# A change to a kernel

A Trainium2 kernel in raw Bass. Each change is traced through the code before it is run; then its result is given, and at the end why.

## The inputs

From the reference program:

~~~python
D_MODEL = 1024
BATCH = 1
SEQ = 512
DEPTH = 1
MEM_LEN = 256
CONV_W = 512
CONV_WIDTH = 3
ATT_HEADS = 8
ATT_DH = 64
ATT_W = ATT_HEADS * ATT_DH
MOBA_BLOCK = 256
MOBA_TOPK = 3
Q_CHUNK = 16
MEM_HEADS = 4
MEM_DH = 128
MEM_W = MEM_HEADS * MEM_DH
NUM_BUCKETS = 32
MAX_EXACT = NUM_BUCKETS // 2
MAX_DISTANCE = 1024
D_FF = 2816
FFN_CONV_WIDTH = 3
N_BRANCHES = 3
RMS_EPS = 1e-6
NEG = -1e30
IN_SPLITS = [CONV_W, CONV_W, CONV_W, ATT_W, ATT_W, ATT_W, MEM_W, D_MODEL, D_MODEL, D_MODEL]
IN_COLS = sum(IN_SPLITS)
IN_OFFSETS = list(np.cumsum(IN_SPLITS)[:-1])
HG_HEADS = 4
HG_DK = 128
HG_DV = 128
HG_WIDTH = HG_HEADS * HG_DV
SA_HEADS = 4
SA_DH = 64
SA_WIDTH = SA_HEADS * SA_DH
MEM_DH_2 = 64
MEM_WIDTH = MEM_HEADS * MEM_DH_2
MIX_WIDTH = HG_WIDTH + SA_WIDTH + MEM_WIDTH
IDX_HEADS = 8
IDX_DH = 64
TOPK_MAX = 256
N_MEM = 256
D_FF_2 = -(-8 * D_MODEL // (3 * 256)) * 256
CHUNK = 64
Q_BLOCK = 128
EPS = 1e-6
IN_WIDTH = sum(IN_SIZES)
f32 = jnp.float32
def setup_inputs(seed=0):
    out = dict(first_inputs(seed))
    for name, value in second_inputs(seed + 1).items():
        if name != "x":
            out[name + "_2"] = value
    return out
def setup_inputs(seed=0):
    import zlib
    import numpy as np
    out = dict(_drawn_inputs(seed))
    spreads = {}
    factors = {'g_mem': 7.573,
     'b_gate': 8.0,
     'ffn_conv_b': 5.857,
     'norm_mix_2': 6.531,
     'norm_mem_2': 41.967,
     'norm_ffn_2': 16.492,
     'hg_out_gain_2': 21.643,
     'sa_q_gain_2': 141.559,
     'sa_k_gain_2': 97.483,
     'mem_q_gain_2': 37.76,
     'mem_k_gain_2': 46.289}
    for name, (base, spread) in spreads.items():
        noise = np.random.default_rng([zlib.crc32(name.encode()), seed]).standard_normal(out[name].shape)
        drawn = base * np.exp(spread * noise) if base else spread * noise
        out[name] = __import__('jax').numpy.asarray(drawn.astype(out[name].dtype))
    for name, factor in factors.items():
        out[name] = (out[name] * factor).astype(out[name].dtype)
    return out
~~~

## The kernel

This version passes the check below. Parts that the changes do not touch are left out, as marked.

~~~python
import math
from contextlib import ExitStack
import numpy as np
import concourse.bass as bass
from concourse import mybir
F32 = mybir.dt.float32
F32R = mybir.dt.float32r
U8 = mybir.dt.uint8
ACT = mybir.ActivationFunctionType
ALU = mybir.AluOpType
AX = mybir.AxisListType
P = 128
D = 1024
KT = D // P
S = 512
# ... lines 16 to 69 left out
LOWS = [("mem", KT), ("x", KT), ("turn_mem", 4), ("turn_att", 4), ("conv", 4), ("merged", KT), ("ffn", KT),
        ("mem_2", KT), ("x_2", KT), ("turn_mix", KT), ("ffn_2", KT)]
# ... lines 72 to 76 left out
NORM_SUMS = {"mix": 8, "ffn": 16, "down": 32, "x_2": 40, "ffn_2": 52}
IW_SCALE = IDXH ** -0.5 * 64 ** -0.5
class Slot:
    def __init__(self, bank, before, ready, load, per=0, ready_per=0):
        self.bank, self.before, self.ready, self.load = bank, before, ready, load
        self.per, self.ready_per = per, ready_per
def plan_banks():
# ... lines 84 to 97 left out
    def loop(name, banks, times, ends, loads):
        own = [b for c, b in enumerate(banks) if c not in ends]
        for c, b in enumerate(banks):
            if c in ends:
                slot[name, c] = Slot(b, used[b] + banks[:c].count(b), ends[c] + 1, ends[c], banks.count(b), loads)
            else:
                earlier = [x for e, x in enumerate(banks[:c]) if e not in ends].count(b)
                slot[name, c] = Slot(b, used[b] + banks[:c].count(b), told[b] + earlier + 1, None, banks.count(b),
                                     own.count(b))
# ... lines 107 to 140 left out
    norm("ffn")
# ... lines 142 to 146 left out
    norm("x_2")
# ... lines 148 to 171 left out
    norm("ffn_2")
# ... lines 173 to 175 left out
class Chain:
    def __init__(self, engine, sem):
        self.engine, self.sem, self.n, self.add = engine, sem, 0, 0
    def __call__(self, ins):
        ins.then_inc(self.sem, 1)
        self.n += 1
        self.engine.wait_ge(self.sem, self.n + self.add)
    def enter(self, i, per):
        self.start, self.per, self.add = self.n, per, i * per
    def leave(self, times):
        assert self.n - self.start == self.per, (self.n - self.start, self.per)
        self.n += self.per * (times - 1)
        self.add = 0
def build(nc, A, out):
    slot = plan_banks()
    ctx = ExitStack()
    with ctx:
# ... lines 193 to 205 left out
        diag = at("diag", 102 * K, [TT, P])
# ... lines 207 to 209 left out
        ident = at("ident", small + 2816, [P])
        ones = at("ones", small + 3328, [P])
        st = at("st", small + 3840, [6, 16])
# ... lines 213 to 301 left out
        mem_tok_in, x_tok_in, tok_sums, mean_ready = (sem(x_) for x_ in ("mem_tok_in", "x_tok_in", "tok_sums",
                                                                         "mean_ready"))
        x_in, vec_in, const_in, onehot_in = (sem(x_) for x_ in ("x_in", "vec_in", "const_in", "onehot_in"))
        mem2_in, mask_in = sem("mem2_in"), sem("mask_in")
        set_up = sem("set_up")
        act_step, dve_step = sem("act_step"), sem("dve_step")
# ... lines 308 to 310 left out
        diag_ready = sem("diag_ready")
# ... lines 312 to 352 left out
        def _(sp):
# ... lines 354 to 389 left out
            sp.dma_start(ident[:, :], A["ident"]).then_inc(const_in, 16)
# ... lines 391 to 418 left out
        def _(pool):
# ... lines 420 to 435 left out
            pool.wait_ge(bank_free[slot["spread", "x_2"].bank], turn(("spread", "x_2")) + 1)
# ... lines 437 to 449 left out
        def _(act):
            link = Chain(act, act_step)
# ... lines 452 to 472 left out
            def root(width, sem_in, value):
                act.wait_ge(sem_in, value)
                nc.scalar.activation(st[:, 1, 0:width], st[:, 0, 0:width], ACT.Sqrt).then_inc(root_ready, 1)
            def norm_root(name, tokens):
                root(tokens // P, bank_free[7], turn(("sum", name)) + 1)
            def raised(hi, src, gain, j):
                nc.scalar.activation(hi, src, ACT.Copy, scale=vcol(gain, j)).then_inc(rounded, 1)
            def keep_rms(name, dst, tokens=S):
                ready(("spread", name))
                frees(("spread", name), nc.scalar.activation(dst[:, 0:tokens], B(("spread", name))[:, 0:tokens],
                                                             ACT.Copy))
            def tokens_out(name, dst, first=0, count=TT):
                for t in range(first, first + count):
                    ready((name, t))
                    frees((name, t), nc.scalar.activation(dst(t), B((name, t))[:, 0:COLS], ACT.Copy,
                                                          scale=st[:, 5, t % TT:t % TT + 1]))
# ... lines 489 to 492 left out
            def attention(kind, count, between=None):
                rb, tb = (row, pT) if kind in ("mem", "att") else (row_2, pT_2)
                for s in range(count + LAG):
# ... lines 496 to 504 left out
                    if s < count:
# ... lines 506 to 520 left out
            def head_root(width):
                n["heads"] += 1
                root(width, heads_ms, n["heads"])
# ... lines 524 to 526 left out
            nc.scalar.activation(st[:, 4, 15:16], ones[:, 0:1], ACT.Sqrt)
# ... lines 528 to 540 left out
            def token_squares(src, count, first):
                for t in range(count):
                    ins = nc.scalar.activation(src[:, t, :], src[:, t, :], ACT.Square,
                                               accum_out=st[:, 4, first + t:first + t + 1])
# ... lines 545 to 549 left out
            for j in range(KT):
                raised(h_hi[:, j, :], x[:, j, :], "g_pre_mix", j)
                if j == 1:
                    root(MT, mean_ready, 1)
# ... lines 554 to 561 left out
            for m in range(2):
                for t in (2 * m, 2 * m + 1):
                    ready(("mem_v", t))
                    frees(("mem_v", t), nc.scalar.activation(mv[:, t % 2, m * COLS:(m + 1) * COLS],
                                                             B(("mem_v", t))[:, 0:COLS], ACT.Copy,
                                                             scale=st[:, 5, 8 + t % 2:9 + t % 2]))
            root(TT, mean_ready, 2)
# ... lines 569 to 575 left out
            def value_tiles(s):
                if s % 2 == 0 and 2 <= s <= 16:
                    tokens_out("v", lambda t: v[:, t % 4, t // 4 * COLS:(t // 4 + 1) * COLS], first=s // 2 - 1, count=1)
# ... lines 579 to 586 left out
            def conv_loads(s):
                if s in CONV_STEPS:
                    round_w(FIRST["cc"] + 2 + CONV_STEPS.index(s))
# ... lines 590 to 623 left out
            norm_root("ffn", S)
            keep_rms("ffn", rms)
# ... lines 626 to 675 left out
            for t in range(4):
                ready(("mem_kv_2", t))
                dst = km_tok if t < 2 else vm
                frees(("mem_kv_2", t), nc.scalar.activation(dst[:, t % 2, :], B(("mem_kv_2", t))[:, 0:M], ACT.Copy,
                                                            scale=st[:, 5, 10 + t % 2:11 + t % 2]))
# ... lines 681 to 685 left out
            norm_root("x_2", S)
            keep_rms("x_2", rms)
# ... lines 688 to 692 left out
            for t in range(TT):
                ins = nc.scalar.activation(iw[:, t, :], B(("iw", 0))[:, t * IDXH:(t + 1) * IDXH], ACT.Copy,
                                           scale=st[:, 5, 4 + t:5 + t])
# ... lines 696 to 730 left out
            link(nc.scalar.activation(abs_z[:, :], abs_z[:, :], ACT.Exp, scale=-1.0))
# ... lines 732 to 741 left out
            for lv in range(LEVELS):
# ... lines 743 to 752 left out
                for t in range((LEVEL_PRODUCTS[lv - 1] if lv else 0) // KT, LEVEL_PRODUCTS[lv] // KT):
                    name, i = LEVEL_LOADS[t // 4], t % 4
                    dst = (tok[0], tok[1], tok[0], sv)[t // 4]
                    tokens_out(name, lambda t: dst[:, t, :], first=i, count=1)
# ... lines 757 to 767 left out
            for t in range(LEVEL_PRODUCTS[LEVELS - 1] // KT, 16):
                tokens_out("sv", lambda t: sv[:, t, :], first=t % 4, count=1)
# ... lines 770 to 775 left out
            def value_gate_tail(s):
                if s % 2 == 0 and 2 <= s <= 16:
                    if s == 2:
                        ready((("level", LEVELS - 1), 1))
                    tokens_out("hi", lambda t: v_hg[:, t % 4, t // 4 * COLS:(t // 4 + 1) * COLS], first=s // 2 - 1,
                               count=1)
                if s % 2 == 0 and 18 <= s <= 32:
# ... lines 783 to 786 left out
                    half_ = st[:, 5, 12 + t % TT:13 + t % TT]
                    nc.scalar.activation(g_tok[t // TT][:, t % TT, :],
                                         B(("hg", t))[:, 0:COLS], ACT.Copy, scale=half_)
                    if t >= 2:
                        act.wait_ge(gate_done, t - 1)
                    ins = nc.scalar.activation(th[t % 2][:, :], B(("hg", t))[:, 0:COLS], ACT.Tanh, scale=half_)
# ... lines 793 to 822 left out
            norm_root("ffn_2", S)
            keep_rms("ffn_2", rms)
# ... lines 825 to 841 left out
                up_2_turn("up_2", i)
            for m in range(2, 12):
                round_w(FIRST["down_2"] + m)
        @block.vector
        def _(dve):
            link = Chain(dve, dve_step)
            n = {"sum": 0, "root": 0, "low": 0, "heads": 0}
            def ready(key, i=None):
                dve.wait_ge(*completion(key, i))
            def frees(key, ins):
                ins.then_inc(bank_free[slot[key].bank], 1)
            def wait_free(key, i=None):
                dve.wait_ge(bank_free[slot[key].bank], turn(key, i) + 1)
            def split_w(m, i=None, per=0):
                if i is None and m >= NLOADS:
                    return
                dve.wait_ge(hi_ready, m + 1 if i is None else m + 1 + per * i)
                nc.vector.tensor_tensor(w_lo[m % 2][:, :], raw[m % 2][:, :], w_hi[m % 2][:, :].bitcast(F32),
                                        ALU.subtract).then_inc(lo_ready, 1)
            def split_part(m, part):
                if part == 0:
                    dve.wait_ge(hi_ready, m + 1)
                cut = slice(part * SLOT // 2, (part + 1) * SLOT // 2)
                ins = nc.vector.tensor_tensor(w_lo[m % 2][:, cut], raw[m % 2][:, cut],
                                              w_hi[m % 2][:, cut].bitcast(F32), ALU.subtract)
                if part == 1:
                    ins.then_inc(lo_ready, 1)
            def add_squares(first, tokens=S, into=None):
                into = ssq if into is None else into
                src = square[n["sum"] % 2][:, 0:tokens]
                dve.wait_ge(squared, n["sum"] + 1)
                if first:
                    nc.vector.tensor_copy(into[:, 0:tokens], src).then_inc(summed, 1)
                else:
                    dve.wait_ge(summed, n["sum"])
                    nc.vector.tensor_tensor(into[:, 0:tokens], into[:, 0:tokens], src, ALU.add).then_inc(summed, 1)
# ... lines 878 to 890 stand in the diff
                frees(("sum", name), nc.vector.tensor_scalar(st[:, 0, 0:width], B(("sum", name))[:, 0:width],
                                                             1.0 / D, EPS, ALU.mult, ALU.add))
                wait_free(("sum", name))
                inverse_root(width)
                if extra:
                    nc.vector.tensor_copy(st[:, 5, 10:12], st[:, 2, tokens // P:width]).then_inc(rms_col, 1)
                if keep is not None:
                    ins = nc.vector.tensor_copy(st[:, 5, keep:keep + tokens // P], st[:, 2, 0:tokens // P])
                    if name == "x_2":
# ... lines 900 to 908 stand in the diff
                nc.vector.tensor_tensor(lo, src, hi.bitcast(F32), ALU.subtract).then_inc(split, 1)
                if key is not None:
                    dve.wait_ge(split, n["low"])
                    dve.sem_inc(bank_free[slot[key].bank], 1)
            def low_gained(lo, src, gain, hi, j):
                n["low"] += 1
                dve.wait_ge(rounded, n["low"])
                nc.vector.scalar_tensor_tensor(out=lo, in0=src, scalar=vcol(gain, j), in1=hi.bitcast(F32),
                                               op0=ALU.mult, op1=ALU.subtract).then_inc(split, 1)
            def residual(name, src, gain, next_gain, tiles, between=None):
                spread = B(("spread", name))[:, :]
                ready(("spread", name))
                for j in tiles:
                    ins = nc.vector.scalar_tensor_tensor(out=src(j), in0=src(j), scalar=vcol(gain, j), in1=spread,
                                                         op0=ALU.mult, op1=ALU.mult)
                    if j == KT - 1:
                        frees(("spread", name), ins)
                        wait_free(("spread", name))
                    else:
                        link(ins)
                    nc.vector.tensor_tensor(x[:, j, :], x[:, j, :], src(j), ALU.add).then_inc(x_ready, 1)
                    if j > 1:
                        low_gained(h_lo[:, j - 1, :], x[:, j - 1, :], next_gain, h_hi[:, j - 1, :], j - 1)
                        add_squares(False)
                    if j == 0:
                        low_gained(h_lo[:, j, :], x[:, j, :], next_gain, h_hi[:, j, :], j)
                        add_squares(True)
                    if between is not None:
                        between(j)
                if j == KT - 1:
                    low_gained(h_lo[:, j, :], x[:, j, :], next_gain, h_hi[:, j, :], j)
                    add_squares(False)
            def times_rms(name, loads, dst, scale=None):
                for m in range(loads):
                    split_w(FIRST[name] + m + 1)
                    for t in (2 * m, 2 * m + 1):
                        ready((name, t))
# ... lines 946 to 954 left out
            def attention(kind, count, bias_of, dst, between=None):
                rb = row if kind in ("mem", "att") else row_2
                for s in range(count + LAG + 1):
                    if s < count:
                        w = UNIT0[kind] + s
                        _, h, i, keys = UNITS[w]
                        ready(("S", w))
                        S_ = B(("S", w))[:, 0:keys]
                        scale = 1.0
                        if UNITS[w][0] in ("mem", "mem_2"):
                            link(nc.vector.reduce_max(mx[:, w % 8, 0:1], S_, AX.X))
                            scale = MDH ** -0.5 if kind == "mem" else 1.0
                        else:
                            if w >= NLP:
                                ready(("T", w - NLP))
                            frees(("S", w), nc.vector.tensor_tensor_reduce(
                                out=rb[w % NLP][:, 0:keys], in0=S_, in1=bias_of(h, i), scale=1.0, scalar=-3e38,
                                op0=ALU.add, op1=ALU.max, accum_out=mx[:, w % 8, 0:1]))
                            wait_free(("S", w))
                        nc.vector.tensor_scalar(mx[:, w % 8, 1:2], mx[:, w % 8, 0:1], -scale, None, ALU.mult
                                                ).then_inc(neg_max, 1)
                    if s >= LAG + 1:
                        w = UNIT0[kind] + s - LAG - 1
                        _, h, i, keys = UNITS[w]
                        dve.wait_ge(exp_ready, w + 1)
                        link(nc.vector.reciprocal(mx[:, w % 8, 3:4], mx[:, w % 8, 2:3]))
                        ready(("O", w))
                        d = dst(h, i) if kind != "mem_2" else dst(h, i, UNITS[w][0])
                        frees(("O", w), nc.vector.tensor_scalar(d, B(("O", w))[:, 0:d.shape[-1]], mx[:, w % 8, 3:4],
                                                                None, ALU.mult))
                    if between is not None:
                        between(s)
            def turned(name, tiles, hi, lo):
                for j in tiles:
                    low_part(lo(j), B((name, j))[:, :], hi(j), (name, j))
            def token_norm(tokens, first, keep):
                count = tokens // P
# ... lines 992 to 1002 stand in the diff
                low_gained(mn_lo[:, j, :], memT[:, j, :], "g_mem", mn_hi[:, j, :], j)
                if j in (1, KT // 2):
                    part_ = int(j > 1)
                    cut = slice(part_ * SLOT // 2, (part_ + 1) * SLOT // 2)
                    dve.wait_ge(hi_ready if part_ else hi_half, 1)
                    nc.vector.tensor_tensor(w_lo[0][:, cut], raw[0][:, cut], w_hi[0][:, cut].bitcast(F32), ALU.subtract
                                            ).then_inc(lo_ready if part_ else lo_half, 1)
            split_w(1)
            dve.wait_ge(const_in, 16)
            token_norm(M, 8, 8)
            for j in range(KT):
                low_gained(h_lo[:, j, :], x[:, j, :], "g_pre_mix", h_hi[:, j, :], j)
                if j == 1:
                    split_w(2)
                if j == 5:
                    split_w(3)
                    dve.wait_ge(bank_free[6], turn(("spread", "mem")) + 1)
                    for t in (2, 3, 0, 1):
                        ready(("mem_k", t))
                        frees(("mem_k", t), nc.vector.tensor_tensor(mk[:, t, :], B(("mem_k", t))[:, 0:M], rms_mem[:, :],
                                                                    ALU.mult))
            split_w(4)
            token_norm(S, 10, 0)
            split_w(5)
            wait_free(("spread", "x"))
            for t in range(4):
                ready(("qm", t))
                normal("qm", t, qm[:, t, :])
                if t == 1:
                    split_w(6)
            split_w(FIRST["v"] + 1)
            attention("mem", MHEADS * TT, None, lambda h, i: o_tok[:, i, h * MDH:(h + 1) * MDH],
                      between=lambda s: s in (8, 9) and split_part(FIRST["q"], s - 8))
            turned("turn_mem", range(4), lambda j: br_hi[:, 8 + j, :], lambda j: br_lo[:, 8 + j, :])
            times_rms("q", 2, lambda t: q[:, t, :], DH ** -0.5)
            for m in range(2):
                split_w(FIRST["k"] + m + 1)
# ... lines 1040 to 1049 left out
            def conv_branch(s):
                for part_ in range(2):
                    if s - part_ in CONV_STEPS:
                        split_part(FIRST["cc"] + 2 + CONV_STEPS.index(s - part_), part_)
                if s - 1 in CONV_TILE[4:8]:
                    t = CONV_TILE.index(s - 1) - 4
                    link(nc.vector.tensor_scalar(cy[:, t, :], u[:, t % 2, :], vcol("conv_mix_w", 8 + t), None, ALU.mult))
                    for back in (1, 2):
                        link(nc.vector.scalar_tensor_tensor(
                            out=cy[:, t, back:], in0=u[:, t % 2, 0:S - back], scalar=vcol("conv_mix_w", 4 * (2 - back) + t),
                            in1=cy[:, t, back:], op0=ALU.mult, op1=ALU.add))
                if s not in CONV_TILE:
                    return
                part_, t = divmod(CONV_TILE.index(s), 4)
# ... lines 1064 to 1066 left out
                elif part_ == 1:
                    wait_free(("cc", t))
                    link(nc.vector.tensor_tensor(cc[:, t, :], cc[:, t, :], rms[:, :], ALU.mult))
# ... lines 1070 to 1072 left out
                else:
                    link(nc.vector.tensor_tensor(cy[:, t, :], cy[:, t, :], rms[:, :], ALU.mult))
                    ready(("cb", t))
                    frees(("cb", t), nc.vector.tensor_tensor(cy[:, t, :], B(("cb", t))[:, :], cy[:, t, :], ALU.mult))
            attention("att", HEADS * TT, toeplitz, lambda h, i: o_tok[:, i, h * DH:(h + 1) * DH], between=conv_branch)
            turned("turn_att", range(4), lambda j: br_hi[:, 4 + j, :], lambda j: br_lo[:, 4 + j, :])
            for t in range(4):
                low_part(br_lo[:, t, :], cy[:, t, :], br_hi[:, t, :])
            dve.wait_ge(split, n["low"])
            for t in range(4):
                nc.vector.memset(merged[:, 2 * t:2 * t + 2, :], 0.0).then_inc(merge_add, 1)
            with dve.Fori(0, 3) as i:
                link.enter(i, 8)
                for half in range(2):
                    for m in range(3):
                        split_w(FIRST["branch"] + 3 * half + m + 1, i, 6)
                        for t in range(2 * m, 2 * m + 2) if m < 2 else ():
                            dve.wait_ge(merge_add, 1 + 4 * half + t + 8 * i)
                            ready(("branch", 8 * half + t), i)
                            normal("branch", 8 * half + t, gate[:, t, :])
                    for t in range(4):
                        c = 8 * half + 4 + t
                        dve.wait_ge(gated, 4 * half + t + 1 + 8 * i)
                        ready(("branch", c), i)
                        link(nc.vector.tensor_tensor(part[t % 2][:, :], B(("branch", c))[:, :], gate[:, t, :],
                                                     ALU.mult))
                        dve.sem_inc(bank_free[4 + t], 1)
                        dve.wait_ge(merge_add, 4 + 4 * half + t + 8 * i)
                        nc.vector.tensor_tensor(merged[:, 4 * half + t, :], merged[:, 4 * half + t, :],
                                                part[t % 2][:, :], ALU.add).then_inc(merge_add, 1)
            link.leave(3)
            for j in range(KT):
                low_part(br_lo[:, j, :], merged[:, j, :], br_hi[:, j, :])
            for m in range(4):
                split_w(FIRST["w_out"] + m + 1)
                for j in (2 * m, 2 * m + 1):
                    add_squares(j == 0)
            norm_scale("mix", S)
# ... lines 1111 to 1118 stand in the diff
            def up_turn(name, i=None):
                it = 0 if i is None else i + 1
                for m in range(2):
                    if i is not None:
                        split_w(FIRST["up"] + m + 4, i, 2)
                    elif m:
                        split_w(FIRST["up"] + 3)
                    for c in (2 * m, 2 * m + 1):
                        ready((name, c), i)
                        normal(name, c, tap[c % 2][:, :])
                    for c in (2 * m, 2 * m + 1):
                        wait_free((name, c), i)
                        dve.wait_ge(seed, 4 * it + (c + 1))
                        col = VEC["ffn_conv_w"] + c % 2 + (FT if m else 0)
                        link(nc.vector.scalar_tensor_tensor(
                            out=y[c][:, 1:], in0=tap[c % 2][:, 0:S - 1],
                            scalar=vec[:, bass.ds(2 * it + (col + 2 * FT), 1)], in1=y[c][:, 1:], op0=ALU.mult,
                            op1=ALU.add))
                        nc.vector.scalar_tensor_tensor(
                            out=y[c][:, 2:], in0=tap[c % 2][:, 0:S - 2], scalar=vec[:, bass.ds(2 * it + col, 1)],
                            in1=y[c][:, 2:], op0=ALU.mult, op1=ALU.add).then_inc(conv_done, 1)
                    dve.wait_ge(conv_done, 4 * it + (2 * m + 2))
                for c in range(2):
                    dve.wait_ge(act_gate, 2 * it + (c + 1))
                    nc.vector.tensor_tensor(y[2 + c][:, :], y[2 + c][:, :], y[c][:, :], ALU.mult).then_inc(prod, 1)
                for c in range(2):
                    dve.wait_ge(a_up, 2 * it + (c + 1))
                    nc.vector.tensor_tensor(a_lo[:, bass.ds(1024 * it + 512 * c, 512)], y[2 + c][:, :],
                                            a_hi[:, bass.ds(1024 * it + 512 * c, 512)].bitcast(F32), ALU.subtract
                                            ).then_inc(a_down, 1)
            up_turn("up_first")
            with dve.Fori(0, FT // 2 - 1) as i:
                link.enter(i, 4)
                up_turn("up", i)
            link.leave(FT // 2 - 1)
            dve.wait_ge(a_down, FT + 2)
            for g in range(4):
                for m in range(3):
                    if 3 * g + m + 2 <= 12:
                        split_w(FIRST["down"] + 3 * g + m + 2)
                    if m:
                        j = 2 * g + m - 1
                        low_gained(mn2_lo[:, j, :], mem2T[:, j, :], "norm_mem_2", mn2_hi[:, j, :], j)
                        add_squares(j == 0, M, ssq_mem)
                for j in (2 * g, 2 * g + 1):
                    add_squares(j == 0)
            norm_scale("down", S, extra=M)
            split_w(FIRST["mem_kv_2"] + 1)
            dve.wait_ge(bank_free[3], turn(("down", 3), 1) + 1)
            def between(j):
                if j == 0:
                    split_w(FIRST["iq"])
                if j == 2:
                    split_w(FIRST["iq"] + 1)
            out_tile = lambda j: down[:, j * S:(j + 1) * S]
# ... lines 1174 to 1181 stand in the diff
                dve.wait_ge(heads_sq, n["heads"])
                heads = lambda a: a[:, :, :].rearrange("p t (h d) -> p (t h) d", d=64)
                link(nc.vector.tensor_reduce(st[:, 0, 0:width], heads(sq), AX.X, ALU.add))
                link(nc.vector.tensor_scalar(st[:, 0, 0:width], st[:, 0, 0:width], 1.0 / 64, EPS, ALU.mult, ALU.add))
                dve.sem_inc(heads_ms, 1)
                inverse_root(width)
                nc.vector.tensor_tensor(heads(src), heads(src), st[:, 2, 0:width].unsqueeze(2)
                                        .to_broadcast([P, width, 64]), ALU.mult).then_inc(heads_norm, 1)
            wait_free(("spread", "x_2"))
            for t in range(4):
                ready(("iq", t))
                normal("iq", t, iq[:, t, :])
            head_norm(km_tok, km_sq, M)
            link(nc.vector.memset(ik[0][64:P, :], 0.0))
            link(nc.vector.memset(ik[1][0:64, :], 0.0))
            ready(("ik", 0))
            link(nc.vector.tensor_tensor(ik[0][0:64, :], B(("ik", 0))[0:64, :], rms[0:64, :], ALU.mult))
            frees(("ik", 0), nc.vector.tensor_tensor(ik[1][64:P, :], B(("ik", 0))[64:P, :], rms[64:P, :], ALU.mult))
            link(nc.vector.tensor_scalar(vec[:, VEC["sa_q_gain"]:VEC["sa_q_gain"] + 2],
                                         vec[:, VEC["sa_q_gain"]:VEC["sa_q_gain"] + 2], 64 ** -0.5, None, ALU.mult))
            split_w(FIRST["hf"])
            dve.wait_ge(set_up, 4)
            wait_free(("iw", 0))
            for w, (i, h) in enumerate(IDX):
                keys = P * (i + 1)
                wait_free(("idx", w))
                if w:
                    dve.wait_ge(relu_used, w)
                nc.vector.scalar_tensor_tensor(out=sel[:, i, 0:keys], in0=relu[w % 2][:, 0:keys],
                                               scalar=iw[:, i, h:h + 1], in1=sel[:, i, 0:keys], op0=ALU.mult,
                                               op1=ALU.add).then_inc(relu_used, 1)
            dve.wait_ge(relu_used, len(IDX))
            for i in range(1, TT):
                link(nc.vector.tensor_tensor(sel[:, i, P * i:P * (i + 1)], sel[:, i, P * i:P * (i + 1)], causal[:, :],
                                             ALU.add))
            def top_keys(first, last):
                for r in range(first, last):
                    i, step = 1 + r // (TOPK // 8), r % (TOPK // 8)
                    scores = sel[:, i, 0:P * (i + 1)]
                    link(nc.vector.max(st[:, 4, 0:8], scores))
                    link(nc.vector.match_replace(scores, in_to_replace=st[:, 4, 0:8], in_values=scores,
                                                 imm_value=TAKEN))
                    if step == TOPK // 8 - 1:
                        link(nc.vector.tensor_scalar(scores, scores, TAKEN, NEG, ALU.not_equal, ALU.mult))
# ... lines 1226 to 1233 left out
            for m in range(2):
                if m == 0:
                    dve.wait_ge(log_in, 4)
                    dve.wait_ge(log_ready, 1)
                    link(nc.vector.scalar_tensor_tensor(out=sfx[:, :], in0=lf[:, :], scalar=0.0, in1=abs_z[:, :],
                                                        op0=ALU.max, op1=ALU.add))
# ... lines 1240 to 1250 left out
            nc.vector.tensor_scalar(st[:, 5, 12:16], st[:, 5, 0:4], 0.5, None, ALU.mult).then_inc(half_rms, 1)
            def keep(h, lv, key):
                ready(key)
                frees(key, nc.vector.copy_predicated(
                    aT[:, h, :].rearrange("p (c t) -> p c t", t=P),
                    masks[:, lv, :].unsqueeze(1).to_broadcast([P, TT, P]),
                    B(key)[:, :].rearrange("p (c t) -> p c t", t=P)))
            def keep_level(lv):
                l_ = 1 << lv
                for c in range(2):
# ... lines 1261 to 1264 left out
                    frees(key, nc.vector.copy_predicated(
                        aT[:, 2 * c:2 * c + 2, :].rearrange("p h t -> p (h t)")
                        .rearrange("p (c n two l) -> p c n two l", c=2 * TT, two=2, l=l_)[:, :, :, 1, :],
                        masks[:, lv, :].rearrange("p (n two l) -> p n two l", two=2, l=l_)[:, :, 1, :].unsqueeze(1)
                        .to_broadcast([P, 2 * TT, P // (2 * l_), l_]),
                        B(key)[:, :].rearrange("p (c n l) -> p c n l", c=2 * TT, l=l_)))
            for lv in range(LEVELS):
# ... lines 1272 to 1278 left out
                nc.vector.tensor_tensor(pairs(sfx)[:, :, 0, :], pairs(sfx)[:, :, 0, :],
                                        pairs(lf)[:, :, 1, half - 1:half].to_broadcast([P, blocks, half]),
                                        ALU.subtract).then_inc(suffix_ready, 1)
                dve.wait_ge(suffix_ready, lv + 1)
                nc.vector.tensor_tensor(pairs(lf)[:, :, 1, :], pairs(lf)[:, :, 1, :],
                                        pairs(lf)[:, :, 0, half - 1:half].to_broadcast([P, blocks, half]),
                                        ALU.add).then_inc(prefix_ready, 1)
                if lv == 0:
                    for h in range(HG):
                        keep(h, LEVELS, ("self", h))
# ... lines 1289 to 1300 left out
            link(nc.vector.tensor_tensor(qf[:, :], qf[:, :], z[1][:, :], ALU.mult))
            def value_gate_tail(s):
# ... lines 1303 to 1307 left out
                if TAIL + 3 <= s < TAIL + 6:
                    c = s - TAIL - 3
                    ready(("state", c))
                    if c == 0:
                        link(nc.vector.tensor_copy(state[:, 0, :, :], B(("state", 0))[:, :]
                                                   .rearrange("p (h d) -> p h d", d=HDK)))
                    else:
                        for h in range(HG):
                            ins = nc.vector.scalar_tensor_tensor(
                                out=state[:, c, h, :], in0=state[:, c - 1, h, :], scalar=e_last[:, h, c:c + 1],
                                in1=B(("state", c))[:, h * HDK:(h + 1) * HDK], op0=ALU.mult, op1=ALU.add)
                        link(ins)
                    dve.sem_inc(bank_free[slot["state", c].bank], 1)
                    dve.sem_inc(state_ready, 1)
                if TAIL + 6 <= s < TAIL + 10:
                    c = s - TAIL - 6
                    dve.wait_ge(squared, n["sum"] + 1)
                    nc.vector.tensor_reduce(st[:, 0, HG * c:HG * (c + 1)], hg_sq[c % 2][:, :]
                                            .rearrange("p (h d) -> p h d", d=HDK), AX.X, ALU.add).then_inc(summed, 1)
                    n["sum"] += 1
                if s == NORM_HG - 1:
                    dve.wait_ge(summed, n["sum"])
                    link(nc.vector.tensor_scalar(st[:, 0, :], st[:, 0, :], 1.0 / HDK, EPS, ALU.mult, ALU.add))
                    dve.sem_inc(heads_ms, 1)
                    n["heads"] += 1
                if s == NORM_HG:
                    inverse_root(HG * TT)
                if s % 2 == 0 and 18 <= s <= 32:
                    t = s // 2 - 9
                    wait_free(("hg", t))
                    g_ = g_tok[t // TT][:, t % TT, :]
                    nc.vector.scalar_tensor_tensor(out=g_, in0=th[t % 2][:, :], scalar=1.0, in1=g_, op0=ALU.add,
                                                   op1=ALU.mult).then_inc(gate_done, 1)
                if NORM_HG + 2 <= s < NORM_HG + 2 + TT:
                    c = s - NORM_HG - 2
                    dve.wait_ge(gate_done, TT + c + 1)
                    wait_free(("o_hg", c))
                    for h in range(HG):
                        o_ = mix[:, c, MIX_HG + h * HDK:MIX_HG + (h + 1) * HDK]
                        ins = nc.vector.scalar_tensor_tensor(
                            out=o_, in0=o_, scalar=st[:, 2, HG * c + h:HG * c + h + 1],
                            in1=g_tok[h // 2][:, c, h % 2 * HDK:(h % 2 + 1) * HDK], op0=ALU.mult, op1=ALU.mult)
                    ins.then_inc(hg_scaled, 1)
            attention("mem_2", 2 * SAH * TT, lambda h, i: sel[:, i, 0:P * (i + 1)] if i else causal[:, :],
                      lambda h, i, unit: mix[:, i, (MIX_MEM if unit == "mem_2" else MIX_SA) + h * 64:
                                             (MIX_MEM if unit == "mem_2" else MIX_SA) + (h + 1) * 64],
                      between=value_gate_tail)
            for j in range(KT):
                if 2 <= j < 6:
                    low_gained(mo_lo[:, j, :], B(("turn_mix", j))[:, :], "hg_out_gain", mo_hi[:, j, :], 0)
                    dve.wait_ge(split, n["low"])
                    dve.sem_inc(bank_free[slot["turn_mix", j].bank], 1)
                else:
                    turned("turn_mix", (j,), lambda j: mo_hi[:, j, :], lambda j: mo_lo[:, j, :])
            for m in range(4):
                split_w(FIRST["w_out_2"] + m + 1)
                for j in (2 * m, 2 * m + 1):
                    ready(("w_out_2", j))
                    frees(("w_out_2", j), nc.vector.tensor_tensor(x[:, j, :], B(("w_out_2", j))[:, :], x[:, j, :],
                                                                  ALU.add))
                for j in (2 * m, 2 * m + 1):
# ... lines 1369 to 1376 stand in the diff
                if i is not None:
                    split_w(FIRST["up_2"] + 4, i, 2)
                dve.wait_ge(prod, FT + 2 * it)
                for c in range(2):
                    ready((name, c), i)
                    normal(name, c, y[c][:, :])
                if i is not None:
                    split_w(FIRST["up_2"] + 5, i, 2)
                else:
                    split_w(FIRST["up_2"] + 3)
                dve.wait_ge(a_down, FT + 2 + 2 * it)
                for c in range(2):
                    ready((name, 2 + c), i)
                    normal(name, 2 + c, y[2 + c][:, :])
                for c in range(2):
                    wait_free((name, 2 + c), i)
                    dve.wait_ge(act_gate, FT + 2 * it + (c + 1))
                    nc.vector.tensor_tensor(y[2 + c][:, :], y[2 + c][:, :], y[c][:, :], ALU.mult).then_inc(prod, 1)
                for c in range(2):
                    dve.wait_ge(a_up, FT + 2 * it + (c + 1))
                    nc.vector.tensor_tensor(a_lo[:, bass.ds(1024 * it + 512 * c, 512)], y[2 + c][:, :],
                                            a_hi[:, bass.ds(1024 * it + 512 * c, 512)].bitcast(F32), ALU.subtract
                                            ).then_inc(a_down, 1)
            up_2_turn("up_2_first")
            with dve.Fori(0, FT // 2 - 1) as i:
                up_2_turn("up_2", i)
            for g in range(4):
                for m in range(3):
                    split_w(FIRST["down_2"] + 3 * g + m + 2)
                for j in (2 * g, 2 * g + 1):
                    ready(("down_2", j % 4), j // 4)
                    frees(("down_2", j % 4), nc.vector.tensor_tensor(x[:, j, :], B(("down_2", j % 4))[:, :],
                                                                     x[:, j, :], ALU.add))
        @block.tensor
        def _(pe):
            n = {"diag": 0, "heads": 0}
            def claim(key, i=None):
# ... lines 1414 to 1425 left out
            def feature_tile(o, m, c, ah, al, tokens=S, ktiles=KT, fresh=None, first=True, last=True, kk_=None):
                for kt in range(kk_ or ktiles):
# ... lines 1428 to 1430 left out
                    ins = product(o[:, 0:tokens], w(m, 1, ktiles)[:, kt, cs], w(m, 0, ktiles)[:, kt, cs], ah(kt),
# ... lines 1432 to 1450 left out
            def norm_sum(name, tokens, *sources):
                claim(("sum", name))
                pe.wait_ge(summed, NORM_SUMS[name])
                columns_ = [src[:, c * P:(c + 1) * P] for src, count in sources or ((ssq, tokens),)
                            for c in range(count // P)]
# ... lines 1456 to 1458 left out
            def norm_spread(name, tokens=S):
                n["diag"] += 1
                claim(("spread", name))
                pe.wait_ge(diag_ready, n["diag"])
                done(("spread", name), nc.tensor.matmul(B(("spread", name))[:, 0:tokens], ones[:, :],
                                                        diag[:, 0:tokens // P, :].rearrange("p c t -> p (c t)"),
# ... lines 1465 to 1487 left out
            def attention(kind, count, qk, vv, between=None):
                rb, tb = (row, pT) if kind in ("mem", "att") else (row_2, pT_2)
                for s in range(count + LAG + 1):
                    if LAG <= s < count + LAG and UNITS[UNIT0[kind] + s - LAG][0] in ("mem", "mem_2"):
                        u_ = UNIT0[kind] + s - LAG
                        pe.wait_ge(exp_ready, u_ + 1)
                        pe.sem_inc(bank_free[slot["S", u_].bank], 1)
                    if s < count:
# ... lines 1496 to 1499 left out
                        done(("S", u_), nc.tensor.matmul(B(("S", u_))[:, 0:keys], q_, k_, start=True, stop=True))
                    if LAG <= s < count + LAG:
# ... lines 1502 to 1505 left out
                        for c in range(keys // P):
                            ins = nc.tensor.transpose(B(("T", u_))[:, c * P:(c + 1) * P],
                                                      rb[u_ % NLP][:, c * P:(c + 1) * P], ident[:, :])
# ... lines 1509 to 1521 left out
            def turns(name, count, src, blocks):
                for j in range(count):
                    claim((name, j))
                    for t in range(blocks):
                        ins = nc.tensor.transpose(B((name, j))[:, t * P:(t + 1) * P], src(j, t), ident[:, :])
# ... lines 1527 to 1544 left out
            for c in range(2, 4):
                claim(("mem_k", c))
                done(("mem_k", c), feature_tile(B(("mem_k", c)), 1, c - 2, lambda kt: mn_hi[:, kt, :],
                                                lambda kt: mn_lo[:, kt, :], tokens=M))
# ... lines 1549 to 1586 left out
            def all_read(kind, count):
                for w_ in range(UNIT0[kind] + count - 2, UNIT0[kind] + count):
# ... lines 1589 to 1644 left out
            together("up_first", FIRST["up"], LOW_END["merged"], "ffn")
            norm_spread("ffn")
# ... lines 1647 to 1685 left out
            together("iq", FIRST["iq"], LOW_END["mem_2"], "x_2")
            norm_spread("x_2")
            def turn_heads(name, src, tokens):
                n["heads"] += 1
                pe.wait_ge(heads_norm, n["heads"])
                turns(name, 2, lambda f, t: src[:, t, f * P:(f + 1) * P], tokens // P)
# ... lines 1692 to 1702 left out
            for t in range(TT):
                ins = nc.tensor.transpose(B(("iw", 0))[:, t * IDXH:(t + 1) * IDXH],
                                          iwT[0:IDXH, t * P:(t + 1) * P], ident[0:IDXH, 0:IDXH])
# ... lines 1706 to 1722 left out
            def level_products(first, last):
                for p_ in range(first, last):
                    t, kt = divmod(p_, KT)
                    ld, key, ts = FIRST["sq"] + t // 4, (LEVEL_LOADS[t // 4], t % 4), slice(t % TT * P, (t % TT + 1) * P)
                    if p_ in TURNS or p_ - 3 in TURNS:
# ... lines 1728 to 1734 left out
                        for i in range(TT):
                            ins = nc.tensor.transpose(B((name, f))[:, i * P:(i + 1) * P], src[:, i, f * P:(f + 1) * P],
                                                      ident[:, :])
# ... lines 1738 to 1772 left out
            def tail(k):
                if 0 <= k < 3:
# ... lines 1775 to 1778 left out
                    for h in range(HG):
                        ins = nc.tensor.transpose(B(("turn_kd", c))[:, h * P:(h + 1) * P], chunk(kk, h, c), ident[:, :])
# ... lines 1781 to 1801 left out
            def mix_turn(j):
                claim(("turn_mix", j))
                for t in range(TT):
                    ins = nc.tensor.transpose(B(("turn_mix", j))[:, t * P:(t + 1) * P], mix[:, t, j * P:(j + 1) * P],
                                              ident[:, :])
# ... lines 1807 to 1836 left out
            feature_loads("w_out_2", 4, fresh=LOW_END["x_2"],
                          act=(lambda kt: mo_hi[:, kt, :], lambda kt: mo_lo[:, kt, :]))
            together("up_2_first", FIRST["up_2"], LOW_END["turn_mix"], "ffn_2")
            norm_spread("ffn_2")
# ... lines 1841 to 1894 left out
def kernel(**inputs):
# ... lines 1896 to 1898 left out
    arrays = {
# ... lines 1900 to 1907 left out
        "ident": np.eye(P, dtype=np.float32),
# ... lines 1909 to 1920 left out
~~~

## The check

Each version is built for the chip and then run in the instruction-level simulator with its race detector on. The run must end, and the outputs must be finite and agree with the reference within bounds. A version can fail by a data race, a semaphore race, a deadlock, NaN or inf, wrong values, a read of memory that it has not written, or a refusal by the build. The simulator fills memory that was never written with NaN and refuses most reads of bytes that still belong to an earlier tile.

## Change 1, to the kernel above

~~~diff
--- before.py
+++ after.py
@@ -878,13 +878,17 @@
                 n["sum"] += 1
             def inverse_root(width):
                 n["root"] += 1
-                ms, r, t = st[:, 0, 0:width], st[:, 2, 0:width], st[:, 3, 0:width]
+                ms, rr, r, half_ = (st[:, x_, 0:width] for x_ in range(4))
+                link(nc.vector.tensor_scalar(half_, ms, -0.5, None, ALU.mult))
                 dve.wait_ge(root_ready, n["root"])
                 link(nc.vector.reciprocal(r, st[:, 1, 0:width]))
-                link(nc.vector.tensor_tensor(t, r, r, ALU.mult))
-                link(nc.vector.tensor_tensor(t, t, ms, ALU.mult))
-                link(nc.vector.tensor_scalar(t, t, -0.5, 1.5, ALU.mult, ALU.add))
-                link(nc.vector.tensor_tensor(r, r, t, ALU.mult))
+                link(nc.vector.tensor_tensor(rr, r, r, ALU.mult))
+                link(nc.vector.tensor_tensor(rr, rr, half_, ALU.mult))
+                link(nc.vector.scalar_tensor_tensor(out=r, in0=rr, scalar=1.5, in1=r, op0=ALU.add, op1=ALU.mult))
+            def make_diag(count):
+                nc.vector.tensor_tensor(diag[:, 0:count, :], ident[:, :].unsqueeze(1).to_broadcast([P, count, P]),
+                                        st[:, 2, 0:count].unsqueeze(2).to_broadcast([P, count, P]), ALU.mult
+                                        ).then_inc(diag_ready, 1)
             def norm_scale(name, tokens, keep=None, extra=0):
                 width = (tokens + extra) // P
                 ready(("sum", name))
@@ -900,9 +904,7 @@
                         link(ins)
                         ins = nc.vector.tensor_scalar(st[:, 5, 4:8], st[:, 5, 0:4], IW_SCALE, None, ALU.mult)
                     ins.then_inc(rms_col, 1)
-                for c in range(tokens // P):
-                    ins = nc.vector.tensor_scalar(diag[:, c, :], ident[:, :], st[:, 2, c:c + 1], None, ALU.mult)
-                ins.then_inc(diag_ready, 1)
+                make_diag(tokens // P)
             def low_part(lo, src, hi, key=None):
                 n["low"] += 1
                 dve.wait_ge(rounded, n["low"])
@@ -992,11 +994,10 @@
                 dve.wait_ge(tok_sums, 1 + keep_of.index(keep))
                 nc.vector.tensor_scalar(st[:, 0, 0:count], st[:, 4, first:first + count], 1.0 / D, EPS, ALU.mult, ALU.add
                                         ).then_inc(mean_ready, 1)
+                dve.wait_ge(mean_ready, 1 + keep_of.index(keep))
                 inverse_root(count)
                 nc.vector.tensor_copy(st[:, 5, keep:keep + count], st[:, 2, 0:count]).then_inc(rms_col, 1)
-                for c in range(count):
-                    ins = nc.vector.tensor_scalar(diag[:, c, :], ident[:, :], st[:, 2, c:c + 1], None, ALU.mult)
-                ins.then_inc(diag_ready, 1)
+                make_diag(count)
             keep_of = (8, 0)
             dve.wait_ge(vec_in, 16)
             for j in range(KT):
@@ -1111,8 +1112,8 @@
             split_w(FIRST["up"] + 1)
             wait_free(("w_out", KT - 1))
             residual("mix", lambda j: mixed[:, j, :], "g_post_mix", "g_pre_ffn", range(KT))
+            norm_scale("ffn", S)
             split_w(FIRST["up"] + 2)
-            norm_scale("ffn", S)
             for c in range(2):
                 nc.vector.memset(y[2 + c][:, :], 0.0).then_inc(a_down, 1)
             wait_free(("spread", "ffn"))
@@ -1174,8 +1175,8 @@
             residual("down", out_tile, "g_post_ffn", "norm_mix_2", range(4), between)
             dve.wait_ge(w_used, FIRST["mem_kv_2"] + 2)
             residual("down", out_tile, "g_post_ffn", "norm_mix_2", range(4, KT))
+            norm_scale("x_2", S, keep=0)
             split_w(FIRST["idx"])
-            norm_scale("x_2", S, keep=0)
             def head_norm(src, sq, tokens):
                 width = tokens // P * SAH
                 n["heads"] += 1
@@ -1369,8 +1370,8 @@
                     low_gained(h_lo[:, j, :], x[:, j, :], "norm_ffn_2", h_hi[:, j, :], j)
                     add_squares(j == 0)
             split_w(FIRST["up_2"] + 1)
+            norm_scale("ffn_2", S)
             split_w(FIRST["up_2"] + 2)
-            norm_scale("ffn_2", S)
             wait_free(("spread", "ffn_2"))
             def up_2_turn(name, i=None):
                 it = 0 if i is None else i + 1
~~~

### Trace

1. The hunks in order.
   - Hunk 1 rewrites `inverse_root`. `st` rows 0 to 3 become `ms`, `rr`, `r`, `half_`, so row 1 (ACT's square root) is now also scratch. It adds `make_diag`, which writes `diag` and increments `diag_ready`.
   - Hunk 2 replaces the diagonal loop in `norm_scale` with `make_diag(tokens // P)`.
   - Hunk 3 does the same in `token_norm` and adds a wait on `mean_ready`.
   - Hunks 4, 5 and 6 move `norm_scale` for "ffn", "x_2" and "ffn_2" ahead of one `split_w` each (`up`+2, `idx`, `up_2`+2).

2. Arithmetic of hunk 1. The old code gives t = r·r·ms, then t = 1.5 − 0.5t, then r = r·t. The new code gives half = −0.5·ms, rr = r·r, rr = rr·half, r = (rr + 1.5)·r. The operands of `scalar_tensor_tensor(out=r, in0=rr, scalar=1.5, in1=r, op0=ALU.add, op1=ALU.mult)` form (rr + 1.5)·r, which is the same Newton step; multiplying by −0.5 is exact. As a trial, ms = 4 and r = 0.5 give half = −2, rr = 0.25, rr = −0.5 and r = 1.0·0.5 = 0.5. The values hold. The in-place output names the same elements as `in1`, with no partial overlap.

3. Is `ms` complete when the new first instruction reads it? That instruction stands before the `root_ready` wait, so it no longer gets ACT's implied ordering. The Trainium skill's VectorE page warns that a read after a write on that same engine is not safe without a semaphore, so each caller needs its own wait.
   - `norm_scale`: the write of row 0 is `frees(("sum", name), ...)`, followed by `wait_free(("sum", name))` and then `inverse_root(width)`. Ordered.
   - `token_norm`: the write increments `mean_ready`, and the added `dve.wait_ge(mean_ready, 1 + keep_of.index(keep))` follows. With `keep_of = (8, 0)`, keep 8 waits for 1 and keep 0 waits for 2, matching the first and second increments. The same values appear in ACT's `root(MT, mean_ready, 1)` and `root(TT, mean_ready, 2)`.
   - `head_norm`: both writes are inside `link`, so they are complete before `sem_inc(heads_ms, 1)`.
   - `value_gate_tail`: at `NORM_HG - 1` the scaling of row 0 is linked, and `inverse_root(HG * TT)` runs a step later.
   
   All four callers are covered.

4. Row 1 is now written by two engines. ACT writes `st[:, 1, 0:width]` and increments `root_ready`. DVE waits for `n["root"]`, reads row 1 in the linked `reciprocal`, and only then writes `rr`. So write after read and write after write are ordered within one call. Could ACT's next square root land while DVE still uses `rr`? Every `root` first waits for a signal issued by DVE (`mean_ready`, bank 7's freeing, or `heads_ms`). In DVE program order that signal is issued after the previous call's last `link`, whose wait confirms that `rr` was read. ACT's next write is therefore behind it.

5. Row 3 and the overlap with ACT. While DVE computes `half_`, ACT may be running the square root: ACT reads row 0 and writes row 1, while DVE reads row 0 and writes row 3. Shared reads of SBUF are no conflict, and the written ranges differ. Widths reach 16 in `inverse_root(HG * TT)` and `st` is `[6, 16]`, so nothing leaves its row. In the printed code row 3 has no other user; readers in ACT's left-out lines cannot be seen.

6. Link counts. The old body linked five instructions: reciprocal, two multiplies, scale, multiply. The new one links five: half, reciprocal, two multiplies, the fused step. `link.enter(i, 8)` and `link.enter(i, 4)` count loop bodies, and neither calls `inverse_root`. The asserts in `leave` are unaffected.

7. `make_diag` shapes. Output is `diag[:, 0:count, :]`, that is [128, count, 128]. `ident[:, :].unsqueeze(1)` broadcasts over c, and `st[:, 2, 0:count].unsqueeze(2)` broadcasts over the columns. So element (p, c, j) is ident[p, j]·st[p, 2, c], as in the loop. `count` is 2 for M = 256 and 4 for S = 512, within TT; for "down" the width is 6 but `make_diag` gets 4. Both inputs are SBUF at partition 0, so they start in one quadrant and the two-input hang condition is not met. A zero step is only on sources. `head_norm` uses the same column broadcast form with `tensor_tensor`, so the operand is expressible there.

8. Readiness for `make_diag`. Row 2's last write is linked. `ident` is written by a DMA incrementing `const_in` by 16, and `dve.wait_ge(const_in, 16)` precedes the first `token_norm`. One increment of `diag_ready` remains per norm, now on the only instruction that writes, so PE's `pe.wait_ge(diag_ready, n["diag"])` covers all columns.

9. Overwriting `diag` while PE reads it. The second `token_norm` follows `dve.wait_ge(bank_free[6], turn(("spread", "mem")) + 1)` in the j == 5 branch, so the first spread is finished. "ffn" follows `residual("mix")`, which did `ready(("spread", "mix"))`. "x_2" follows `residual("down")`, likewise. "ffn_2" comes after `wait_free(("spread", "x_2"))`. The same waits order the next `reciprocal` into row 2 after the old diagonal instruction, since PE waited for its increment.

10. Hunks 4 to 6: can moving `norm_scale` before a split starve PE or ACT? For "ffn", DVE now waits for ("sum", "ffn"), which PE makes around `together("up_first", FIRST["up"], LOW_END["merged"], "ffn")`; the body is left out. The first turn has c = 0..3 with two tiles per load, so it uses loads `up` and `up`+1. Split `up`+1 is issued before `residual("mix")`, and the split of `up` comes earlier by the one-ahead pattern. Load `up`+2 belongs to the loop's first trip, after `norm_spread("ffn")`. PE's sum needs `summed` at 16, met by `residual`.

11. ACT's side of the same move. In the old order DVE waited for hi of `up`+2 before issuing `ms`, so ACT could not place that rounding after `norm_root("ffn", S)`; it is earlier. The rounding needs raw data and the w_hi slot of `up`, released by PE's first-turn products, not by the delayed split. Rounding `up`+3 uses the other slot, whose split `up`+1 is already done. Rounding `up`+4 would need PE to use `up`+2, which is behind the spread. No cycle appears.

12. "x_2": `between` issues splits `iq` and `iq`+1, the two loads for four tiles, and `idx` is the following load. "ffn_2": split `up_2`+1 stays ahead and `up_2`+2 belongs to the loop. The order is the same as in step 10. The delayed splits still run before DVE waits for `("spread", ...)` to be freed, and they write the same `w_lo[m % 2]` under the same `hi_ready` wait. Their number and order against each other do not change, so `lo_ready` counts match.

13. Weighing. No ordering hole, shape fault or cycle was found; the left-out body of `together` is the main uncertainty. The riskiest new access is the early read of `ms` in `half_`, closed in `token_norm` by the added `mean_ready` wait and in `norm_scale` by `wait_free(("sum", name))`. Next is the reuse of row 1, closed by the links before each signal to ACT. The forecast is a pass.

Verdict before the run: it passes the check (chance of passing: 90 in 100).

### Result

The version passed the check. It also gave the right result on a Trainium2 chip.

## Why change 1 passed

A near version failed with a data race:

~~~text
RaceCondition: Single-core race (core 0)
READ(st_68) without proper synchronization with prior op WRITE(st_68) which is DVE instruction #12, but this READ is only synchronized with DVE instructions through #0.
Prior Instruction I-2001 : DVE TensorScalarPtr wait:S[tok_sums]>=1 out=[dt.float32@st_68_set:[[96, 128], [1, 2]]] in=[dt.float32@st_68_set+72:[[96, 128], [1, 2]], 0.0009765625, 0.000001] op0=AluOpType.mult reverse0=False op1=AluOpType.add reverse1=False apply_transpose=False is_tensor_scalar_addr=False is_scalar_tensor_tensor=False is_tensor_tensor_scan=False negate_second_output=False  update:S[mean_ready]++1
[cut]
~~~

From that version to this one:

~~~diff
--- before.py
+++ after.py
@@ -995,4 +995,5 @@
                 nc.vector.tensor_scalar(st[:, 0, 0:count], st[:, 4, first:first + count], 1.0 / D, EPS, ALU.mult, ALU.add
                                         ).then_inc(mean_ready, 1)
+                dve.wait_ge(mean_ready, 1 + keep_of.index(keep))
                 inverse_root(count)
                 nc.vector.tensor_copy(st[:, 5, keep:keep + count], st[:, 2, 0:count]).then_inc(rms_col, 1)
~~~

The riskiest place is the new first line of `inverse_root`, `link(nc.vector.tensor_scalar(half_, ms, -0.5, None, ALU.mult))`. It reads row 0 of `st` before `dve.wait_ge(root_ready, n["root"])`. In the earlier kernel `ms` was first read after that wait. ACT's `root` waits on `mean_ready` before it raises `root_ready`, so the wait also covered DVE's own write of row 0. The moved read loses that cover.

In `token_norm` the line that restores it is `dve.wait_ge(mean_ready, 1 + keep_of.index(keep))`, which waits for 1 and then for 2. The near version differs only by lacking this line. Its message names a write to `st_68` by a DVE TensorScalarPtr that waits `S[tok_sums]>=1`, has constants 0.0009765625 (1/1024) and 0.000001, and updates `S[mean_ready]++1`. That is the first `token_norm` write. The reader is not named; it is likely the `half_` instruction.

The deciding rule shows in the message: a DVE read of what DVE wrote needs a wait or an explicit drain between them; the Trainium skill's VectorE page likewise warns that such a read is not safe without a semaphore.

The other callers have their own waits: `wait_free(("sum", name))` in `norm_scale`, and `link` in `head_norm` and `value_gate_tail`. Row 1, now DVE scratch too, is safe because ACT's next `root` waits for a DVE signal issued after the last linked read.

The trace in hindsight. The forecast was right. Step 3 decided it: it asked whether `ms` was complete at the early read and closed each of the four callers, including the exact `mean_ready` values that the near version lacked. Recounted: five links before and five after, widths up to 16 in `[6, 16]`, diagonal counts 2 and 4. Steps 10 to 12 rested partly on left-out lines, the bodies of `together` and ACT's rounding loads; the clean run settles that the moved `norm_scale` calls cause no deadlock in the simulator, and the chip run gave the right result. Step 9 does not treat the "mix" and "down" norms; `wait_free(("spread", "x"))` and `wait_free(("spread", "ffn"))` cover them.

To carry over. When a read is moved ahead of a cross-engine wait, find which same-engine write that wait had also been covering, and check that every caller of the helper has its own completion wait on that write.
